# A change to a kernel

A Trainium2 kernel in Tile. Each change is traced through the code before it is run; then its result is given, and at the end why.

## The inputs

From the reference program:

~~~python
D_MODEL = 1024
BATCH = 1
SEQ = 1024
DEPTH = 1
N_HEADS = 8
HEAD_DIM = 64
ATTN_WIDTH = N_HEADS * HEAD_DIM
IDX_HEADS = 8
IDX_DIM = 64
TOPK_MAX = 256
Q_BLOCK = 128
CONV_CH = 512
CONV_WIDTH = 31
D_FF = -(-8 * D_MODEL // (3 * 256)) * 256
N_MOD = 6
EPS = 1e-6
kernel_name = "hybrid_dsa_conformer_gated_block"
_drawn_inputs = setup_inputs
def setup_inputs(seed: int = 0) -> dict:
    key = jax.random.key(seed)
    ks = jax.random.split(key, 20)
    n_in = sum(_in_split_sizes())
    def nrm(k, shape, fan_in, gain=1.0):
        return jax.random.normal(k, shape, jnp.float32) * (gain * fan_in ** -0.5)
    def gain_vec(k, shape):
        return 1.0 + 0.02 * jax.random.normal(k, shape, jnp.float32)
    def small(k, shape):
        return 0.02 * jax.random.normal(k, shape, jnp.float32)
    return {
        "x": jax.random.normal(ks[0], (BATCH, SEQ, D_MODEL), jnp.float32),
        "c": jax.random.normal(ks[1], (BATCH, D_MODEL), jnp.float32),
        "norm_mix_g": gain_vec(ks[2], (DEPTH, D_MODEL)),
        "w_in": nrm(ks[3], (DEPTH, D_MODEL, n_in), D_MODEL),
        "w_dw": nrm(ks[4], (DEPTH, CONV_WIDTH, 1, CONV_CH), CONV_WIDTH),
        "b_dw": small(ks[5], (DEPTH, CONV_CH)),
        "conv_ln_g": gain_vec(ks[6], (DEPTH, CONV_CH)),
        "conv_ln_b": small(ks[7], (DEPTH, CONV_CH)),
        "w_attn_proj": nrm(ks[8], (DEPTH, ATTN_WIDTH, D_MODEL), ATTN_WIDTH),
        "w_conv_proj": nrm(ks[9], (DEPTH, CONV_CH, D_MODEL), CONV_CH),
        "w_out": nrm(ks[10], (DEPTH, D_MODEL, D_MODEL), D_MODEL),
        "norm_ffn_g": gain_vec(ks[11], (DEPTH, D_MODEL)),
        "w_ffn_in": nrm(ks[12], (DEPTH, D_MODEL, 2 * D_FF), D_MODEL),
        "w_ffn_out": nrm(ks[13], (DEPTH, D_FF, D_MODEL), D_FF),
        "w_ada": nrm(ks[14], (DEPTH, D_MODEL, N_MOD * D_MODEL), D_MODEL, 0.5),
        "b_ada": small(ks[15], (DEPTH, N_MOD * D_MODEL)),
        "norm_final_g": gain_vec(ks[16], (D_MODEL,)),
    }
def setup_inputs(seed=0):
    import zlib
    import numpy as np
    out = dict(_drawn_inputs(seed))
    spreads = {}
    factors = {'norm_mix_g': 5.052,
     'b_dw': 8.0,
     'conv_ln_g': 24.801,
     'conv_ln_b': 25.67,
     'norm_ffn_g': 8.0,
     'norm_final_g': 8.029}
    for name, (base, spread) in spreads.items():
        noise = np.random.default_rng([zlib.crc32(name.encode()), seed]).standard_normal(out[name].shape)
        drawn = base * np.exp(spread * noise) if base else spread * noise
        out[name] = __import__('jax').numpy.asarray(drawn.astype(out[name].dtype))
    for name, factor in factors.items():
        out[name] = (out[name] * factor).astype(out[name].dtype)
    return out
~~~

## The kernel

This version passes the check below. Parts that the changes do not touch are left out, as marked.

~~~python
import itertools
import numpy as np
from collections import deque
from contextlib import ExitStack
import concourse.bass as bass
import concourse.tile as tile
from concourse import mybir
from concourse.masks import make_identity
from concourse._compat import with_exitstack
# ... lines 10 to 15 stand in the diff
DRAM = bass.MemoryType.DRAM
P = 128
S = 1024
D = 1024
KC = 8
NH = 8
TB = 8
DFF = 2816
NF = DFF // P
CW = 31
EPS = 1e-6
BIG = 1.0e30
TOPK = 256
RSQRT_MAGIC = float(0x5F3759DF)
C_Q, C_K, C_V, C_QI, C_KI = 0, 512, 1024, 1536, 2048
C_UA, C_UG, C_GA, C_GB = 2120, 2632, 3144, 4168
@with_exitstack
def block_kernel(ctx, tc, x, c, norm_mix_g, w_in, w_dw, b_dw, conv_ln_g, conv_ln_b, w_attn_proj,
                 w_conv_proj, w_out, norm_ffn_g, w_ffn_in, w_ffn_out, w_ada, b_ada, norm_final_g, out):
    nc = tc.nc
    v_ = nc.vector
    s_ = nc.scalar
    g_ = nc.gpsimd
    x = x[0]
    out = out[0]
    w_in = w_in[0]
    w_ffn_in = w_ffn_in[0]
    w_ffn_out = w_ffn_out[0]
    w_ada = w_ada[0]
    w_ap = w_attn_proj[0]
    w_cp = w_conv_proj[0]
    w_o = w_out[0]
    uid = [0]
    def nm(base):
        uid[0] += 1
        return f"{base}_{uid[0]}"
    cpool = ctx.enter_context(tc.tile_pool(name="cpool", bufs=1))
    wpool = ctx.enter_context(tc.tile_pool(name="wpool", bufs=2))
    hpool = ctx.enter_context(tc.tile_pool(name="hpool", bufs=2))
    ps1 = ctx.enter_context(tc.tile_pool(name="ps1", bufs=2, space=PSUM))
    dpool = ctx.enter_context(tc.tile_pool(name="dpool", bufs=1, space=DRAM))
    def pool(stack, name, side="left"):
        return stack.enter_context(tc.tile_pool(name=name, bufs=1, side=side, reuse_waits="tile"))
    def cst(shape, name, dt=F32):
        return cpool.tile(shape, dt, name=name, tag=name)
    def H(name):
        return hpool.tile([P, KC, 2, 512], F32R, name=nm(name), tag="H")
    def pj():
        return ps1.tile([P, 512], F32, name=nm("pj"), tag="pj", bufs=2)
    def pt():
        return ps1.tile([P, 512], F32, name=nm("pt"), tag="pt", bufs=2)
    def pv():
        return ps1.tile([P, 512], F32, name=nm("pv"), tag="pv", bufs=1)
    def qk():
        return ps1.tile([P, 512], F32, name=nm("qk"), tag="qk", bufs=3)
    def dram(name, shape):
        return dpool.tile(list(shape), F32, name=name, tag=name)
    ident = cst([P, P], "ident")
    make_identity(nc, ident)
    ones = cst([P, 1], "ones")
    g_.memset(ones, 1.0)
    def rsqrt(dst, src, n, scale):
        v = cpool.tile([P, n], F32, name=nm("rv"), tag=f"rv{n}", bufs=2)
        hv = cpool.tile([P, n], F32, name=nm("rh"), tag=f"rh{n}", bufs=2)
        tmp = cpool.tile([P, n], F32, name=nm("rs"), tag=f"rs{n}", bufs=2)
        v_.tensor_scalar(v, src, scale, EPS, op0=ALU.mult, op1=ALU.add)
        v_.tensor_scalar(dst.bitcast(I32), v.bitcast(I32), 1, None, op0=ALU.logical_shift_right)
        v_.tensor_scalar(hv, src, -0.5 * scale, -0.5 * EPS, op0=ALU.mult, op1=ALU.add)
        v_.tensor_scalar(dst.bitcast(I32), dst.bitcast(I32), -1.0, RSQRT_MAGIC, op0=ALU.mult, op1=ALU.add)
        for _ in range(3):
            if n == 1:
                v_.scalar_tensor_tensor(tmp, dst, hv, dst, op0=ALU.mult, op1=ALU.mult)
            else:
                v_.tensor_tensor(tmp, hv, dst, op=ALU.mult)
                v_.tensor_tensor(tmp, tmp, dst, op=ALU.mult)
            v_.scalar_tensor_tensor(dst, tmp, 1.5, dst, op0=ALU.add, op1=ALU.mult)
    def after(ins, prev):
        tc.add_manual_dep(ins.ins, prev.ins.name,
                          mybir.DependencyInfo(mybir.DependencyClass.NoSync, mybir.DependencyReason.DATA),
                          reason="order")
    lo_eng = [g_]
    def split_w(st, view, places=None, eng=None):
        hi, lo = places or [wpool.tile([P, 1024], F32R, name=nm(t), tag=t, bufs=2) for t in ("wh", "wl")]
# ... lines 99 to 101 left out
    def load_wcols(w, n0, m=P, nk=KC, places=None, st=None, eng=None):
        if st is None:
            st = wpool.tile([P, 1024], F32, name=nm("ws"), tag="ws", bufs=2)
# ... lines 105 to 124 left out
    cols = cst([P, nrow], "cols")
    dwc = cst([P, CW * 4], "dwc")
# ... lines 127 to 133 left out
    v_.tensor_scalar(ln_half, ln_half, 0.5, None, op0=ALU.mult)
# ... lines 135 to 137 left out
    cact = cst([P, KC], "cact")
    c_col = cols[:, off["c"] : off["c"] + KC]
    s_.activation(cact, c_col, AF.Tanh, scale=0.5)
    v_.scalar_tensor_tensor(cact, cact, 1.0, c_col, op0=ALU.add, op1=ALU.mult)
    v_.tensor_scalar(cact, cact, 0.5, None, op0=ALU.mult)
    mods = cst([P, 48], "mods")
    def norm_tiles(xt, junk):
        n = len(xt)
        ss = cpool.tile([P, n], F32, name=nm("ss"), tag=f"ss{n}", bufs=2)
        rst = cpool.tile([P, n], F32, name=nm("rst"), tag=f"rst{n}", bufs=2)
        for i, t in enumerate(xt):
            s_.activation(junk(i), t, AF.Square, accum_out=ss[:, i : i + 1])
        rsqrt(rst, ss, n, 1.0 / D)
        return rst
    def c_wide(pl):
        t = pl.tile([P, KC, 32], F32, name=nm("c32"), tag="c32", bufs=1)
        g_.memset(t, 0.0)
# ... lines 155 to 158 left out
    sG = cst([P, KC], "sG")
    first_w = []
    with tc.tile_pool(name="start", bufs=1) as st_pool:
        xs, pieces = [], []
        def T(name, tag, bufs, shape=(P, 1024)):
            return st_pool.tile(list(shape), F32, name=nm(name), tag=tag, bufs=bufs)
# ... lines 165 to 200 left out
        def prep_mod(q4):
# ... lines 202 to 215 left out
            ks = slice(2 * q4, 2 * q4 + 2)
# ... lines 217 to 238 left out
            prep_mod(q4)
            prep_h(q4, 0)
            prep_h(q4, 1)
            if q4:
                mm_first(2 * q4 - 2)
                mm_first(2 * q4 - 1)
        mm_first(6)
        mm_first(7)
    def hview(tiles, half, k):
        d = tiles[half][:, k] if not isinstance(tiles[half], list) else tiles[half][k]
        if isinstance(d, tuple):
            return d
        return d[:, 0, :], d[:, 1, :]
    def mm_block(w, rhs, evac, m=P, nk=KC, halves=(0, 1), bank=pj):
        wh, wl = w
        for half in halves:
            p_ = bank()
            for k in range(nk):
                hh, hl = hview(rhs, half, k)
                nc.tensor.matmul(p_[:m], wh[:, k, :], hh, start=(k == 0), stop=False)
                nc.tensor.matmul(p_[:m], wh[:, k, :], hl, start=False, stop=False)
                nc.tensor.matmul(p_[:m], wl[:, k, :], hh, start=False, stop=(k == nk - 1))
            evac(half, p_)
    def mm_steps(load, rhs, evac, m=P, nk=KC, side=0):
        wh, wl = load()
        for half in range(2):
            p_ = pj()
            for k in range(nk):
                hh, hl = hview(rhs, half, k)
                nc.tensor.matmul(p_[:m], wh[:, k, :], hh, start=(k == 0), stop=False)
                nc.tensor.matmul(p_[:m], wh[:, k, :], hl, start=False, stop=False)
                nc.tensor.matmul(p_[:m], wl[:, k, :], hh, start=False, stop=(k == nk - 1))
                if k == nk - 1:
                    evac(half, p_)
                yield
        run_side(side)
    def proj(n0, evac, m=P, side=0, places=None):
        return mm_steps(lambda: load_wcols(w_in, n0, m, places=places), h0, evac, m, side=side)
    fillq = deque()
    owed = [0.0]
    soon = []
    def step():
        if next(fillq[0], fillq) is fillq:
            fillq.popleft()
            return False
        for e in list(soon):
            e[0] -= 1
            if e[0] == 0:
                soon.remove(e)
                e[1]()
        return True
    def fill(n):
        owed[0] += n
        while owed[0] >= 1.0 and fillq:
            if step():
                owed[0] -= 1.0
        if not fillq:
            owed[0] = 0.0
    def drain(gen=None):
        while fillq and (gen is None or gen in fillq):
            step()
        while soon:
            soon.pop(0)[1]()
    def cyc(fs):
        i = 0
        while True:
            yield fs[i % len(fs)]()
            i += 1
    def hs(half):
        return slice(half * 512, half * 512 + 512)
    tstack, astack = ExitStack(), ExitStack()
    tpool = pool(tstack, "tpool")
    c32 = c_wide(tpool)
    apool = pool(astack, "apool", "right")
    def QT(name, shape=(P, 1024), dt=F32R):
        return tpool.tile(list(shape), dt, name=nm(name), tag="qt", bufs=12)
    def HT(name, tag, bufs):
        return tpool.tile([P, 512], F32, name=nm(name), tag=tag, bufs=bufs)
    PCOLS = {2: 768, 3: 512, 4: 640, 5: 768, 6: 896, 7: 1024}
    def PB(name, tb):
# ... lines 319 to 325 stand in the diff
        return dwc[:, j * 4 + cc : j * 4 + cc + 1]
    rows_d = {seg: dram(f"modrow{seg}", (KC, P)) for seg in (2, 5)}
    def rest_mod():
        for a in (2, 4):
            pm = pv()
            def load(k):
                ts = [AT("mst", t, (P, 1024), bufs=2 if t == "PT" else 1) for t in (("PT", "o"), ("PT", "cz"))[k % 2]]
                for i, t in enumerate(ts):
                    nc.sync.dma_start(t, w_ada[k * P : (k + 1) * P, (a + i) * D : (a + i + 1) * D])
                return ts
            ahead = [load(0), load(1)]
            yield
            yield
            for k in range(KC):
                ts = ahead.pop(0)
                for j in range(4):
                    nc.tensor.matmul(pm[32 * j : 32 * j + 32, :], c32[:, k, :], ts[j // 2][:, hs(j % 2)],
                                     start=(k == 0), stop=(k == KC - 1))
                if k + 2 < KC:
                    ahead.append(load(k + 2))
                yield
            r_ = HT("mr", "sg", 3)
            s_.activation(r_, pm, AF.Copy)
            yield
            pc = pt()
            for n in range(4):
                nc.tensor.transpose(pc[:, n * P : (n + 1) * P], r_[:, n * P : (n + 1) * P], ident)
            ms = slice(a * 8, a * 8 + 16)
            four = lambda t, o: t[:, o : o + 16].rearrange("p (j n) -> p j n", j=4)
            v_.tensor_tensor(four(mods, a * 8), pc.rearrange("p (n j z) -> p j n z", n=4, j=4)[:, :, :, 0],
                             four(cols, off["b_ada"] + a * 8), op=ALU.add)
            yield
        mrows.extend(rows_d)
    def mod_rows():
        for seg in mrows:
            pm = pt()
            nc.tensor.transpose(pm[:KC, :P], mods[:, seg * 8 : seg * 8 + 8], ident)
            r_ = HT("mrow", "sg", 3)[:KC, :P]
            s_.activation(r_, pm[:KC, :P], AF.Copy, scale=0.5 if seg == 2 else 1.0)
            nc.scalar.dma_start(rows_d[seg], r_)
    mrows = []
    def conv_pool(cc, z, y, lo, hi, prs, prev):
        after(g_.tensor_scalar(y[:, lo:hi], z[:, lo:hi], tap(cc, CW - 1), col("b_dw", cc), op0=ALU.mult, op1=ALU.add),
              prev)
        yield
        for sft in range(1, CW):
            a = max(lo, sft)
            pr = prs(sft)
            g_.tensor_scalar(pr[:, : hi - a], z[:, a - sft : hi - sft], tap(cc, CW - 1 - sft), 0.0,
                             op0=ALU.mult, op1=ALU.add)
            g_.tensor_tensor(y[:, a:hi], y[:, a:hi], pr[:, : hi - a], op=ALU.add)
            yield
        nc.sync.dma_start(y_d[cc][:, lo:hi], y[:, lo:hi])
        yield
    rest = rest_mod()
    def side_work():
        yield from rest
    sides = [side_work()]
    def run_side(n):
        for _ in range(n):
            next(sides[0], None)
    y_d = [dram(f"y{i}", (P, S)) for i in range(4)]
    z_d = [dram(f"z{i}", (P, S)) for i in range(4)]
    zs = []
    for cc in range(4):
        sg = [HT("usig", "sg", 3) for _ in range(2)]
        z = QT("z", dt=F32)
        def evac_g(half, p_):
            s_.activation(sg[half], p_, AF.Tanh, scale=0.5)
        def evac_a(half, p_):
            v_.scalar_tensor_tensor(z[:, hs(half)], sg[half], 1.0, p_, op0=ALU.add, op1=ALU.mult)
        if cc == 0:
            w_next = load_wcols(w_in, C_UG + P, places=[QT("wq") for _ in range(2)])
            for ev, pp in zip((evac_g, evac_a), first_p):
                for half in range(2):
                    ev(half, pp[half])
        else:
            for n0, ev in ((C_UG, evac_g), (C_UA, evac_a)):
                if cc == 1 and n0 == C_UG:
                    fillq.append(mm_steps(lambda: w_next, h0, ev, side=SU))
                else:
                    places = [QT("wq") for _ in range(2)] if cc == 1 else None
# ... lines 408 to 412 left out
    def conv_tiles(cc):
        z, y = AT("cz", "cz", (P, 1024)), AT("cy", "cy", (P, 1024))
        nc.sync.dma_start(z, z_d[cc])
        return z, y
    def dconv(cc, z, y, end=S, prev=None):
        first = v_.tensor_scalar(y[:, :end], z[:, :end], tap(cc, CW - 1), col("b_dw", cc), op0=ALU.mult, op1=ALU.add)
        if prev is not None:
            after(first, prev)
# ... lines 421 to 427 left out
    KHH = QT("KHH")
    KLL = QT("KLL")
    wiT = QT("wiT", (8, 1024), F32)
# ... lines 431 to 439 left out
    wi = cst([P, TB, 8], "wi")
    fillq.append(proj(C_KI, evac_ki, m=72, side=1))
    drain()
    def stack_q(half, p_, r, q, scale):
        sl = hs(half)
        o = 64 - r
        s_.activation(q[r : r + 64, sl], p_[r : r + 64, :], AF.Copy, scale=scale)
        v_.scalar_tensor_tensor(q[o : o + 64, sl], p_[r : r + 64, :], scale, q[r : r + 64, sl].bitcast(F32),
                                op0=ALU.mult, op1=ALU.subtract)
    def parts(L):
        return [(0, L)] if L <= 512 else [(0, L // 2), (L // 2, L)]
# ... lines 451 to 457 left out
    def proj_qi(jb):
        QSI[jb] = qs = [QT("QSI") for _ in range(2)]
# ... lines 460 to 464 left out
    sgb_d = [dram(f"sgb{i}", (P, S)) for i in range(KC)]
    o_d = [dram(f"o{i}", (P, S)) for i in range(4)]
    q_d = [dram(f"q{i}", (P, S)) for i in range(KC)]
    def gate(n0, dst, side=0):
        def evac(half, p_):
            sg = HT("gsig", "sg", 3)
            s_.activation(sg, p_, AF.Tanh, scale=0.5)
            nc.scalar.dma_start(dst[:, hs(half)], sg)
        return proj(n0, evac, side=side)
    QS, KH, KL, VT = {}, {}, {}, {}
    def proj_q(p):
        QS[p] = qs = [QT("QS") for _ in range(2)]
        def evac_q(half, p_):
            for a in range(2):
                stack_q(half, p_, a * 64, qs[a], 2.0 ** (2 * p + a - 2))
        yield from proj(C_Q + p * P, evac_q)
    def proj_k(p):
        KH[p], KL[p] = kh, kl = [[QT(n) for _ in range(2)] for n in ("KH", "KL")]
        def evac_k(half, p_):
            sl = hs(half)
            for a in range(2):
                r = a * 64
                hh, ll = kh[a], kl[a]
                s_.activation(hh[r : r + 64, sl], p_[r : r + 64, :], AF.Copy)
                v_.tensor_tensor(ll[r : r + 64, sl], p_[r : r + 64, :], hh[r : r + 64, sl].bitcast(F32),
                                 op=ALU.subtract)
                for t_ in (hh, ll):
                    nc.sync.dma_start(t_[64 - r : 128 - r, sl].bitcast(F32), t_[r : r + 64, sl].bitcast(F32))
        yield from proj(C_K + p * P, evac_k)
    def proj_v(p):
        VT[p] = vt = [QT("V", (P, 4, 2, 2, 64)) for _ in range(2)]
        v32s = []
        def evac_v(half, p_):
            v32 = HT("v32", "sg", 3)
            s_.activation(v32, p_, AF.Copy)
            v32s.append(v32)
        def turn(half):
            v32 = v32s[half]
            t_ = pt()
            for i in range(4):
                nc.tensor.transpose(t_[:, i * P : (i + 1) * P], v32[:, i * P : (i + 1) * P], ident)
            tv = t_.rearrange("p (c h d) -> p c h d", c=4, h=2)
            s_.activation(vt[half][:, :, :, 0, :], tv, AF.Copy)
            v_.tensor_tensor(vt[half][:, :, :, 1, :], tv, vt[half][:, :, :, 0, :].bitcast(F32), op=ALU.subtract)
        for i, _ in enumerate(proj(C_V + p * P, evac_v)):
            yield
            if i == KC + 3:
                turn(0)
        soon.append([6, lambda: turn(1)])
    def gb(n, side=0):
        return gate(C_GB + n * P, sgb_d[n], side)
    qis = [proj_qi(jb) for jb in range(4)]
    fillq += qis + [proj_q(0), proj_k(0), proj_v(0)]
    fillq += [gate(C_GA + n * P, sga_d[n], SB) for n in range(KC)] + [gb(n, SB) for n in range(4)]
    fill(8)
    p_ = pt()
    for tb in range(TB):
        nc.tensor.transpose(p_[:, tb * 8 : tb * 8 + 8], wiT[0:8, tb * P : (tb + 1) * P], ident[0:8, 0:8])
    v_.tensor_scalar(wi, p_[:, :64].rearrange("p (a b) -> p a b", b=8), 8.0 ** -0.5, None, op0=ALU.mult)
    for jb in range(4):
        drain(qis[jb])
        for tb in range(2, TB):
            L = (tb + 1) * P
            if tb % 2:
                run_side(SI)
            for a in range(2):
                j = jb * 2 + a
                r = PB("relu", tb)
                for t_, c0, c1 in qk_mm(QSI[jb][a], KHH, KLL, tb):
                    s_.activation(r[:, c0:c1], t_[:, : c1 - c0], AF.Relu, scale=64.0 ** -0.5)
                if j == 0:
                    v_.tensor_scalar(M[tb], r[:, :L], wi[:, tb, 0:1], None, op0=ALU.mult)
                else:
                    v_.scalar_tensor_tensor(M[tb], r[:, :L], wi[:, tb, j : j + 1], M[tb], op0=ALU.mult, op1=ALU.add)
                fill(RI)
    for tb in range(2, TB):
        dsl = M[tb][:, tb * P : (tb + 1) * P]
        last_m = g_.affine_select(dsl, dsl, pattern=[[-1, P]], compare_op=ALU.is_ge, fill=-BIG, base=0,
                                  channel_multiplier=1)
    for _ in rest:
# ... lines 545 to 562 stand in the diff
            pass
# ... lines 564 to 594 stand in the diff
        else:
# ... lines 596 to 632 stand in the diff
    def ln_load(half, i):
        yls[half, i] = yl = AT("yl", "yl", (P, 4, P)) if i % 2 else HT("yl", "sg", 3).rearrange("p (a b) -> p a b", a=4)
        tb = half * 4 + i
        for cc in range(4):
            nc.sync.dma_start(yl[:, cc, :], y_d[cc][:, tb * P : (tb + 1) * P])
    def ln_stats(half, i):
        if i == 0:
            zn[half] = [AT("zn", t, (P, 1024)) for t in ("cy", "cz")]
        yl = yls[half, i]
        t_ = pt()
        for cc in range(4):
            nc.tensor.transpose(t_[:, cc * P : (cc + 1) * P], yl[:, cc, :], ident)
        zv = zn[half][i // 2][:, (i % 2) * 512 : (i % 2) * 512 + 512]
        s_.activation(zv, t_, AF.Copy)
        st6 = cpool.tile([P, 6], F32, name=nm("st6"), tag="st6", bufs=2)
        mv = cpool.tile([P, 2], F32, name=nm("mv"), tag="mv", bufs=2)
        rs = cpool.tile([P, 1], F32, name=nm("rsd"), tag="rsd", bufs=2)
        v_.bn_stats(st6, zv)
        v_.bn_aggr(mv, st6)
        rsqrt(rs, mv[:, 1:2], 1, 1.0)
        v_.tensor_scalar(zv, zv, mv[:, 0:1], rs, op0=ALU.subtract, op1=ALU.mult)
    def ln_back(half, cc):
        t_ = pt()
        for i in range(4):
            o0 = (i % 2) * 512 + cc * P
            nc.tensor.transpose(t_[:, i * P : (i + 1) * P], zn[half][i // 2][:, o0 : o0 + P], ident)
        c32, th = HT("c32", "sg", 3), AT("th", "yl", (P, 512))
        s_.activation(c32, t_, AF.Identity, scale=col("ln_g", cc), bias=col("ln_b", cc))
        s_.activation(th, t_, AF.Tanh, scale=col("ln_g", cc), bias=col("ln_b", cc))
        v_.scalar_tensor_tensor(c32, th, 1.0, c32, op0=ALU.add, op1=ALU.mult)
        nc.scalar.dma_start(c_d[cc][:, hs(half)], c32)
    packs = ([[0], [1, 3], [2]], [[0], [1], [2], [3], [4], [5, 7], [6]])
    pairs = [{} for _ in range(4)]
    groups = [dict(p=p, a=a, half=half) for p in range(4) for a in range(2) for half in range(2)]
# ... lines 667 to 672 stand in the diff
            g_.memset(pair["sums"], 0.0)
        if "pr" not in g:
            if g["half"] == 0:
                t0, t1 = PB("P", 2), PB("P", 3)
                g["pr"] = {0: t0[:, 0:128], 1: t0[:, 128:384], 2: t0[:, 384:768], 3: t1}
            else:
                g["pr"] = {t: PB("P", t) for t in range(4, 8)}
        init = 3.0e38
        res = qk_mm(QS[p][a], KH[p][a], KL[p][a], tb)
        for i, (t_, c0, c1) in enumerate(res):
            m = pair["mins"][:, tb, a, i : i + 1]
            ttr = v_.tensor_tensor_reduce(t_[:, : c1 - c0], t_[:, : c1 - c0], M[tb][:, c0:c1],
                                          -(2.0 ** -(2 * p + a + 1)), init, op0=ALU.add, op1=ALU.min, accum_out=m)
            first_ttr.append(ttr)
            init = m
        for i, (t_, c0, c1) in enumerate(res):
            s_.activation(g["pr"][tb][:, c0:c1], t_[:, : c1 - c0], AF.Exp, scale=-1.0, bias=m,
                          accum_out=pair["sums"][:, tb, a, i : i + 1])
    def turn_pack(g, pk):
        t_ = pt()
        q0 = 0
        where = {}
        for cch in pk:
            where[cch] = q0
            for tb in range(g["half"] * 4, g["half"] * 4 + 4):
                if tb >= cch:
                    nc.tensor.transpose(t_[:, q0 : q0 + P], g["pr"][tb][:, cch * P : (cch + 1) * P], ident)
                    q0 += P
        PT = AT("PT", "PT", (P, 2, 512), F32R, 2)
        s_.activation(PT[:, 0, :q0], t_[:, :q0], AF.Copy)
        v_.tensor_tensor(PT[:, 1, :q0], t_[:, :q0], PT[:, 0, :q0].bitcast(F32), op=ALU.subtract)
        return PT, where
    def pv_pack(g, pk, PT, where):
        p, a, half, pair = g["p"], g["a"], g["half"], pairs[g["p"]]
        last = pk is packs[half][-1]
        if pk is packs[half][0]:
            g["acc"] = pv()
        acc = g["acc"]
        for cch in pk:
            n = min(4, half * 4 + 4 - cch) * P
            lhs = VT[p][cch // 4][:, cch % 4, a, :, :]
            for e in range(2):
                nc.tensor.matmul(acc[:, 512 - n :], lhs, PT[:, e, where[cch] : where[cch] + n],
                                 start=(cch == 0 and e == 0), stop=(last and cch == pk[-1] and e == 1))
        if last:
            r = a * 64
            if "o" not in pair:
                pair["o"] = AT("o", "o", (P, 1024))
            o = pair["o"]
            t2 = AT("osh", "osh", (P, 512))
            os = o[r : r + 64, hs(half)]
            s_.activation(t2[r : r + 64, :], acc[64 - r : 128 - r, :], AF.Copy)
            s_.activation(os, acc[r : r + 64, :], AF.Copy)
            v_.tensor_tensor(os, os, t2[r : r + 64, :], op=ALU.add)
    def pair_sums(p):
        inv = cpool.tile([P, TB, 2], F32, name=nm("inv"), tag="inv", bufs=2)
        sums = pairs[p]["sums"]
        v_.tensor_tensor(inv, sums[:, :, :, 0], sums[:, :, :, 1], op=ALU.add)
        v_.reciprocal(inv, inv)
        pairs[p]["invr"] = []
        for half in range(2):
            invr = HT("invr", "sg", 3) if half else AT("invr", "osh", (P, 512))
            v_.tensor_copy(invr.rearrange("p (t h d) -> p t h d", t=4, h=2),
                           inv[:, half * 4 : half * 4 + 4, :].unsqueeze(3).to_broadcast([P, 4, 2, 64]))
            pairs[p]["invr"].append(invr)
    def pair_end(p, half):
        o, invr = pairs[p]["o"], pairs[p]["invr"][half]
        t_ = pt()
        for i in range(4):
            nc.tensor.transpose(t_[:, i * P : (i + 1) * P], invr[:, i * P : (i + 1) * P], ident)
        v_.tensor_tensor(o[:, hs(half)], o[:, hs(half)], t_, op=ALU.mult)
        if p < 3 and half:
            nc.scalar.dma_start(o_d[p], o)
    mT = [None, None]
    cT = [[], []]
    def split_c(half, cc):
        if half and mT[1] is None:
            mT[1] = H("mT")
        cl = AT("cl", ("cy", "cz")[cc % 2], (P, 512))
        nc.sync.dma_start(cl, c_d[cc][:, hs(half)])
        if half:
            hi, lo = (mT[1][:, 2 * cc + e, 0, :] for e in range(2))
        else:
            d = QT("cT", (P, 2, 512))
            hi, lo = d[:, 0, :], d[:, 1, :]
        s_.activation(hi, cl, AF.Copy)
        v_.tensor_tensor(lo, cl, hi.bitcast(F32), op=ALU.subtract)
# ... lines 760 to 763 left out
    def conv_steps(n):
        if n == 0:
            mT[0] = H("mT")
        sgb = AT("sgb", ("cy", "cz")[n % 2], (P, 1024))
# ... lines 768 to 784 left out
        for at, f, half, gap in LN_AT:
            ln_at.setdefault((2, at + gap * i), []).append((f, half, i))
        ln_at[3, 1 + i] = [(split_2, 0, i)]
    def split_o(p, half, place):
# ... lines 789 to 793 left out
        if isinstance(place, str):
            d = AT("oT", place, (P, 2, 512), F32R, bufs=2 if place == "PT" else 1)
            hi, lo = d[:, 0, :], d[:, 1, :]
        else:
            hi, lo = (AT("oT", t, (P, 512), F32R) for t in place)
# ... lines 799 to 802 left out
    o_places = ["M7", ("M3", "M4"), ("M5", "M6"), ("P3", "P4"), "P7", ("P5", "P6"), "PT", "PT"]
    unit_at = ([2, 3, 4], [1, 2, 3, 4])
    held = deque()
    later = deque()
    point, rate = 0, 0.0
    def tick(p, weight=1):
        nonlocal point
        point += 1
        fill(rate * weight)
# ... lines 812 to 815 left out
    for tb in range(4):
        unit(groups[0], tb)
        fill(2)
    for gi, g in enumerate(groups):
        p, half = g["p"], g["half"]
        if g["a"] == 0 and half == 0:
# ... lines 822 to 825 left out
            if p == 0:
                z2, y2 = conv_tiles(2)
                sides[0] = itertools.chain(*(conv_pool(2, z2, y2, lo, lo + 512, lambda i: AT("pr", "yl", (P, 512)), last_m)
# ... lines 829 to 832 left out
        nxt = deque()
        if gi + 1 < len(groups):
# ... lines 835 to 837 left out
            nxt += [(g1, g1["half"] * 4 + i) for i in range(4)]
        npk = len(packs[half])
        for i, pk in enumerate(packs[half]):
            turned = turn_pack(g, pk)
            tick(p)
            while nxt and nxt[0][1] % 4 < unit_at[half][i]:
                unit(*nxt.popleft())
# ... lines 845 to 856 left out
    while held:
        fill(4)
        pv_pack(*held.popleft())
    while later:
        fill(4)
# ... lines 862 to 866 left out
    sF = cst([P, KC], "sF")
# ... lines 868 to 871 left out
    def load_wrows(w, k, hi, lo, grow):
        st = wpool.tile([P, 1024], F32, name=nm("ws"), tag="ws", bufs=2)
        nc.sync.dma_start(st, w[k * P : (k + 1) * P, :])
        after(v_.tensor_tensor(st, st, grow, op=ALU.mult), last_o[0])
        s_.activation(hi, st, AF.Copy)
        g_.tensor_tensor(lo, st, hi.bitcast(F32), op=ALU.subtract)
    def load_row(dst, seg):
        nc.sync.dma_start(dst, rows_d[seg].rearrange("a b -> (a b)").unsqueeze(0).to_broadcast([P, D]))
    def quarter(name):
        return gpool.tile([P, 4, 2, 512], F32R, name=nm(name), tag="qr", bufs=3)
    def E8(name, dt=F32R):
        return gpool.tile([P, 2, 1024], dt, name=nm(name), tag="e8", bufs=1)
    grow_m = AT("gm", "o", (P, 1024))
# ... lines 885 to 887 left out
    def load_ap(n):
        return load_wcols(w_ap, n * P, P, 4, st=None if n % 2 else AT("wsp", "P2", (P, 512)))
    w_next = load_ap(0)
    for n in range(KC):
        t_ = AT("sga", ("cy", "cz")[n % 2], (P, 1024))
        nc.sync.dma_start(t_, sga_d[n])
        sga = [t_[:, hs(half)] for half in range(2)]
        q = [AT("q", t, (P, 512)) for t in ("osh", "yl")]
# ... lines 896 to 907 left out
        if n == 7:
            wo[n] = [wpool.tile([P, 1024], F32R, name=nm(t), tag=t, bufs=2) for t in ("wh", "wl")]
# ... lines 910 to 920 left out
    def F4(name, shape=(P, 2, 512), dt=F32):
        return fpool.tile(list(shape), dt, name=nm(name), tag="f4", bufs=7)
    def mm_rows(dst, stat, w, first, last):
        sh, sl = stat
        for i, (a, b) in enumerate(((sh, w[0]), (sh, w[1]), (sl, w[0]))):
            for nh in range(2):
                nc.tensor.matmul(dst[nh], a, b[:, hs(nh)], start=(first and i == 0), stop=(last and i == 2))
    d_wo = cyc([qk, qk, qk, pj, pj])
    x2_d = [dram(f"x2{i}", (P, D)) for i in range(TB)]
# ... lines 930 to 940 left out
    def wo_turn(tb, xn):
        half, i = tb // 4, tb % 4
        h32 = F4("h32", (P, KC, P))
        for kk in range(2):
# ... lines 945 to 952 left out
            if half == 0:
                ks, ts_ = slice(kk * 4, kk * 4 + 4), slice(i * P, (i + 1) * P)
# ... lines 955 to 962 left out
    for tb in range(TB):
# ... lines 964 to 986 left out
    def stage_w(c0):
        st = wpool.tile([P, 1024], F32, name=nm("ws"), tag="ws", bufs=2)
        nc.sync.dma_start(st.rearrange("p (k m) -> p k m", m=P), w_ffn_in[:, c0 : c0 + P].rearrange("(k p) m -> p k m", p=P))
        return st[:, 0:512], st[:, 512:1024]
    def W2(name, tag):
        return wpool.tile([P, 2, 512], F32, name=nm(name), tag=tag, bufs=2)
# ... lines 993 to 995 left out
    def prod(bank, a, b, first=True):
        for k in range(4):
            ks = slice(k * P, (k + 1) * P)
            bh, bl = b[:, k, 0, :], b[:, k, 1, :]
            nc.tensor.matmul(bank, a[:, 0, ks], bh, start=(first and k == 0), stop=False, skip_group_check=True)
# ... lines 1001 to 1018 left out
        v_.tensor_tensor(e0, b, e1, op=ALU.add)
# ... lines 1020 to 1040 left out
        v_.tensor_tensor(g0, b, e1, op=ALU.add)
        b = next(d_ffn)
        prod(b, r["S3"], T3)
        v_.tensor_tensor(g1, b, g0, op=ALU.add)
        v_.tensor_tensor(e1, b, e1, op=ALU.add)
        b = next(d_ffn)
        prod(b, r["S4"], B22)
        v_.tensor_tensor(g0, b, g0, op=ALU.add)
        s_.activation(g0, g0, AF.Silu)
        v_.tensor_tensor(g1, g1, g0, op=ALU.mult)
        b = next(d_ffn)
        prod(b, r["A22"], T4)
        v_.tensor_tensor(e1, b, e1, op=ALU.add)
        v_.tensor_tensor(e0, e0, e1, op=ALU.mult)
# ... lines 1055 to 1062 left out
        v_.tensor_tensor(g0, w, g0, op=ALU.add)
        prod(u, r["S3"], T3, False)
        s_.activation(g1, u, AF.Copy)
        v_.tensor_tensor(g1, w, g1, op=ALU.add)
# ... lines 1067 to 1070 left out
        v_.tensor_tensor(g0, b, g0, op=ALU.add)
        s_.activation(g0, g0, AF.Silu)
        v_.tensor_tensor(g1, g1, g0, op=ALU.mult)
        prod(u, r["A22"], T4, False)
        v_.tensor_tensor(e0, u, e0, op=ALU.mult)
# ... lines 1076 to 1081 left out
        v_.tensor_tensor(s1, a21, a22, op=ALU.add)
        v_.tensor_tensor(s2, s1, a11, op=ALU.subtract)
        v_.tensor_tensor(s3, a11, a21, op=ALU.subtract)
        v_.tensor_tensor(s4, a12, s2, op=ALU.subtract)
# ... lines 1086 to 1094 left out
        v_.tensor_tensor(b11, b12, b11, op=ALU.subtract)
        v_.tensor_tensor(b12, b22, b12, op=ALU.subtract)
        v_.tensor_tensor(b22, b22, b11, op=ALU.subtract)
        v_.tensor_tensor(b21, b21, b22, op=ALU.subtract)
        for op, t in (("T1", b11), ("T3", b12), ("T2", b22), ("T4", b21)):
            nc.scalar.dma_start(tb_d[op][j], t)
    for n in range(NPRE):
        r = st_[n] = {}
        r["a"] = stage_w(order[n] * P)
        for i, nme in enumerate(("A11", "A12")):
            r[nme] = split_a(r["a"][i], g_)
# ... lines 1106 to 1110 left out
    def split_t(dst, src, ts_, eng):
        s_.activation(dst[:, :, 0, ts_], src, AF.Copy)
        t = eng.tensor_tensor(dst[:, :, 1, ts_], src, dst[:, :, 0, ts_].bitcast(F32), op=ALU.subtract)
        if eng is v_:
# ... lines 1115 to 1117 left out
    for i in range(4):
        ts_ = slice(i * P, (i + 1) * P)
        u, v = h2b[i][:, 0:4, :], h2b[i][:, 4:8, :]
        b11, b21 = ([h2a[:, o : o + 4, e, ts_].bitcast(F32) for e in range(2)] for o in (0, 4))
        split_t(B22, v, ts_, g_)
        split_t(T1, u, ts_, v_)
        t_op(v_.tensor_tensor(v, v, u, op=ALU.subtract))
        split_t(T2, v, ts_, v_)
        t_op(v_.tensor_tensor(u, v, b11[0], op=ALU.subtract))
        t_op(v_.tensor_tensor(u, u, b11[1], op=ALU.subtract))
        split_t(T3, u, ts_, g_)
        for e in range(2):
            t_op(v_.scalar_tensor_tensor(v, v, -1.0 if e == 0 else 1.0, b21[e], op0=ALU.mult, op1=ALU.add))
        split_t(T4, v, ts_, g_)
    def split_in(n, *names):
# ... lines 1133 to 1135 left out
        for nme in names:
# ... lines 1137 to 1140 left out
            r[nme] = split_a(src, g_ if n < NPRE and nme in ("S3", "S4", "A22") else v_)
    for n in range(NF):
        if n < NPRE:
            st_[n].pop("a")
# ... lines 1145 to 1183 left out
    def mm3(bank, hi, lo, i, first, last):
        ts_ = slice(i * P, (i + 1) * P)
        nc.tensor.matmul(bank, hi[:, 0, ts_], hi[:, 1, :], start=first, stop=False)
# ... lines 1187 to 1201 left out
    ssq = cst([P, TB, 2], "ssq")
    def sq(y, tb, nh, eng=None):
        jk = F4("jk", (P, 512))
        after(s_.activation(jk, y, AF.Square, accum_out=ssq[:, tb, nh : nh + 1]), last_hi[0])
        (eng or g_).tensor_tensor(y, y, gfin[:, hs(nh)], op=ALU.mult)
    def finish(tb0, n, ys, last=False, first=None):
        ss = cpool.tile([P, n], F32, name=nm("ssf"), tag=f"ss{n}", bufs=2)
        rs = cpool.tile([P, n], F32, name=nm("rsf"), tag=f"rst{n}", bufs=2)
        ins = v_.tensor_tensor(ss, ssq[:, tb0 : tb0 + n, 0], ssq[:, tb0 : tb0 + n, 1], op=ALU.add)
        if first:
            after(ins, first[0])
        rsqrt(rs, ss, n, 1.0 / D)
        for i in range(n):
            tb = tb0 + i
            for nh in range(2):
# ... lines 1217 to 1219 left out
                else:
                    s_.activation(y, y, AF.Copy, scale=rs[:, i : i + 1])
# ... lines 1222 to 1224 left out
    def gated(y, tb, nh):
        g_.tensor_tensor(y, y, gate_f[:, hs(nh)], op=ALU.mult)
        xr = F4("xr", (P, 512))
        nc.sync.dma_start(xr, x2_d[tb][:, hs(nh)])
        g_.tensor_tensor(y, y, xr, op=ALU.add)
# ... lines 1230 to 1241 left out
        v_.tensor_tensor(y, p[i], y, op=ALU.add)
# ... lines 1243 to 1280 left out
        v_.tensor_tensor(y, p[i], y, op=ALU.add)
# ... lines 1282 to 1285 left out
    def last_mm(bs):
        for j, (hi, lo) in enumerate(parts_):
# ... lines 1288 to 1298 left out
    finish(0, 4, [(s1b[:, i, :], e5[:, i, :]) for i in range(4)], first=last_y)
    last_mm((2,))
    last_evac(2)
    for i in range(2):
        finish(4 + i, 1, [(y21[i], y22[i])], first=last_y)
# ... lines 1304 to 1324 left out
~~~

## The check

Each version is built for the chip and then run in the instruction-level simulator with its race detector on. The run must end, and the outputs must be finite and agree with the reference within bounds. A version can fail by a data race, a semaphore race, a deadlock, NaN or inf, wrong values, a read of memory that it has not written, or a refusal by the build. The simulator fills memory that was never written with NaN and refuses most reads of bytes that still belong to an earlier tile. Tile gives a tile its slot at its first write; tiles of one tag take their slots in the order in which the code first writes them, while other ready work may be reordered; a deadlock over slots is found when the kernel is built.

## Change 1, to the kernel above

~~~diff
--- before.py
+++ after.py
@@ -10,6 +10,7 @@
 F32 = mybir.dt.float32
 F32R = mybir.dt.float32r
 I32 = mybir.dt.int32
+BF16 = mybir.dt.bfloat16
 AF = mybir.ActivationFunctionType
 ALU = mybir.AluOpType
 PSUM = bass.MemoryType.PSUM
@@ -319,7 +320,10 @@
         return apool.tile([P, PCOLS[tb]], F32, name=nm(name), tag=f"P{tb}", bufs=1)
     def AT(name, tag, shape, dt=F32, bufs=1):
         return apool.tile(list(shape), dt, name=nm(name), tag=tag, bufs=bufs)
-    M = [apool.tile([P, (tb + 1) * P], F32, name=f"M{tb}", tag=f"M{tb}") for tb in range(TB)]
+    MW = [apool.tile([P, max(tb + 1, tb // 6 * 8) * P], F32, name=f"M{tb}", tag=f"M{tb}") if tb else None
+          for tb in range(TB)]
+    M = [MW[tb][:, : (tb + 1) * P] if tb else MW[1][:, P : 2 * P] for tb in range(TB)]
+    g_.memset(MW[6][:, 7 * P :], -BIG)
     NEARLY, NPOOL, SU, SI, SB, RI = 2, 1, 2, 1, 3, 1.4
     RA, S3, SP = 42.0, 58, 2
     def tap(cc, j):
@@ -545,18 +549,15 @@
         pass
     DD = apool.tile([P, 1024], F32, name="DD", tag="cz", bufs=1)
     g_.iota(DD, pattern=[[1, 1024]], base=-896, channel_multiplier=-1, allow_small_or_imprecise_dtypes=True)
-    for tb in range(2):
-        L = (tb + 1) * P
-        v_.tensor_copy(M[tb], DD[:, (7 - tb) * P : 1024])
-        dsl = M[tb][:, tb * P : L]
-        g_.affine_select(dsl, dsl, pattern=[[-1, P]], compare_op=ALU.is_ge, fill=-BIG, base=0, channel_multiplier=1)
+    v_.tensor_copy(M[1], DD[:, 6 * P : 1024])
+    g_.affine_select(M[0], M[0], pattern=[[-1, P]], compare_op=ALU.is_ge, fill=-BIG, base=0, channel_multiplier=1)
     for cc in range(NEARLY):
         dconv(cc, zs[cc], AT("cy", "cy", (P, 1024)))
     drain()
     for _ in sides[0]:
         pass
     mod_rows()
-    gz, gy = (AT(t, "PT", (P, 1024), bufs=2) for t in ("gz", "gy"))
+    gz, gy = (QT(t, dt=F32) for t in ("gz", "gy"))
     nc.sync.dma_start(gz, z_d[3])
     for lo in (0, 512):
         for _ in conv_pool(3, gz, gy, lo, lo + 512, lambda i: AT("pr", ("osh", "yl")[i % 2], (P, 512)), last_m):
@@ -564,31 +565,28 @@
     blks = [2, 3, 4, 5, 6, 7]
     nb = len(blks)
     nd = 4
+    WIDE = 1024
+    BOUND = float(WIDE - 2 * TOPK + 1)
     F = [cst([P, nb], f"F{i}") for i in range(2)]
     cnt = cst([P, nb], "cnt")
     mk = cst([P, nb], "mk", I32)
     v_.memset(F[0], 0.0)
-    def count(i, op, thr):
+    def count(i, op, thr, each=0.0):
         tb = blks[i]
         jk = PB("jk", tb)
-        v_.tensor_scalar(jk[:, : (tb + 1) * P], M[tb], thr[:, i : i + 1], 0.0, op0=op, op1=ALU.add,
+        v_.tensor_scalar(jk[:, : (tb + 1) * P], M[tb], thr[:, i : i + 1], each, op0=op, op1=ALU.add,
                          accum_out=cnt[:, i : i + 1])
     cur = 0
     for it in range(32):
         bit = 31 - it
         mult = -1.0 if bit == 31 else float(2 ** bit)
         for i in range(nd, nb):
+            jk = apool.tile([P, WIDE], BF16, name=nm("jka"), tag=f"P{blks[i]}", bufs=1)
+            s_.activation(jk, MW[blks[i]], AF.Sign, scale=-1.0, bias=F[cur][:, i : i + 1], accum_out=cnt[:, i : i + 1])
+        for i in range(nd):
             L = (blks[i] + 1) * P
-            jk = PB("jka", blks[i])
-            s_.activation(jk[:, :L], M[blks[i]], AF.Sign, scale=-1.0, bias=F[cur][:, i : i + 1],
-                          accum_out=cnt[:, i : i + 1])
-        for i in range(nd):
-            count(i, ALU.is_ge, F[cur])
-        v_.tensor_scalar(mk[:, :nd], cnt[:, :nd], float(TOPK), mult, op0=ALU.is_lt, op1=ALU.mult)
-        for i in range(nd, nb):
-            L = (blks[i] + 1) * P
-            v_.tensor_scalar(mk[:, i : i + 1], cnt[:, i : i + 1], float(L - 2 * TOPK + 1), mult,
-                             op0=ALU.is_gt, op1=ALU.mult)
+            count(i, ALU.is_lt, F[cur], (BOUND + 0.5 + TOPK - 1 - L) / L)
+        v_.tensor_scalar(mk, cnt, BOUND, mult, op0=ALU.is_gt, op1=ALU.mult)
         f, n = F[cur].bitcast(I32), F[1 - cur].bitcast(I32)
         if bit > 0:
             v_.scalar_tensor_tensor(n, mk, 1 << (bit - 1), f, op0=ALU.bitwise_xor, op1=ALU.bitwise_xor)
@@ -596,37 +594,39 @@
             v_.tensor_tensor(n, mk, f, op=ALU.bitwise_xor)
         cur = 1 - cur
     V = F[cur]
-    nxt = cst([P, nb], "nxt")
+    least = cst([P, nb], "nxt")
     sel = cst([P, nb], "sel")
-    for i in range(nd, nb):
+    rem = cst([P, nb], "rem")
+    def settle():
+        for i in range(nd, nb):
+            tb = blks[i]
+            L = (tb + 1) * P
+            count(i, ALU.is_gt, V)
+            up, up2 = QT("up", dt=F32), QT("up2", dt=F32)
+            v_.tensor_scalar(up[:, :L], M[tb], V[:, i : i + 1], 2.0 * BIG, op0=ALU.is_le, op1=ALU.mult)
+            v_.tensor_tensor_reduce(up2[:, :L], up[:, :L], M[tb], 1.0, 3.0e38, op0=ALU.add, op1=ALU.min,
+                                    accum_out=least[:, i : i + 1])
+        tl = slice(nd, nb)
+        v_.tensor_scalar(sel[:, tl], cnt[:, tl], float(TOPK), None, op0=ALU.is_ge)
+        v_.tensor_tensor(least[:, tl], least[:, tl], sel[:, tl], op=ALU.mult)
+        v_.tensor_scalar(sel[:, tl], cnt[:, tl], float(TOPK), None, op0=ALU.is_lt)
+        v_.tensor_tensor(V[:, tl], V[:, tl], sel[:, tl], op=ALU.mult)
+        v_.tensor_tensor(V[:, tl], V[:, tl], least[:, tl], op=ALU.add)
+    def block_mask(i):
         tb = blks[i]
-        L = (tb + 1) * P
+        if i == nd:
+            settle()
         count(i, ALU.is_gt, V)
-        up = PB("up", tb)
-        up2 = AT("up2", "o", (P, 1024))
-        v_.tensor_scalar(up[:, :L], M[tb], V[:, i : i + 1], 2.0 * BIG, op0=ALU.is_le, op1=ALU.mult)
-        v_.tensor_tensor_reduce(up2[:, :L], up[:, :L], M[tb], 1.0, 3.0e38, op0=ALU.add, op1=ALU.min,
-                                accum_out=nxt[:, i : i + 1])
-    tl = slice(nd, nb)
-    v_.tensor_scalar(sel[:, tl], cnt[:, tl], float(TOPK), None, op0=ALU.is_ge)
-    v_.tensor_tensor(nxt[:, tl], nxt[:, tl], sel[:, tl], op=ALU.mult)
-    v_.tensor_scalar(sel[:, tl], cnt[:, tl], float(TOPK), None, op0=ALU.is_lt)
-    v_.tensor_tensor(V[:, tl], V[:, tl], sel[:, tl], op=ALU.mult)
-    v_.tensor_tensor(V[:, tl], V[:, tl], nxt[:, tl], op=ALU.add)
-    for i in range(nb):
-        count(i, ALU.is_gt, V)
-    rem = cst([P, nb], "rem")
-    v_.tensor_scalar(rem, cnt, float(-TOPK), None, op0=ALU.add)
-    for i, tb in enumerate(blks):
+        v_.tensor_scalar(rem[:, i : i + 1], cnt[:, i : i + 1], float(-TOPK), None, op0=ALU.add)
         L = (tb + 1) * P
         dv = DD[:, (7 - tb) * P : 1024]
-        eq = PB("eq", tb)
-        cum = AT("cum", "o", (P, 1024))
+        eq, cum = QT("eq", dt=F32), QT("cum", dt=F32)
         v_.tensor_scalar(eq[:, :L], M[tb], V[:, i : i + 1], -1.0, op0=ALU.is_equal, op1=ALU.mult)
         v_.tensor_tensor_scan(cum[:, :L], eq[:, :L], eq[:, :L], 0.0, op0=ALU.add, op1=ALU.min)
         v_.scalar_tensor_tensor(eq[:, :L], cum[:, :L], rem[:, i : i + 1], eq[:, :L], op0=ALU.is_ge, op1=ALU.mult)
         v_.scalar_tensor_tensor(eq[:, :L], M[tb], V[:, i : i + 1], eq[:, :L], op0=ALU.is_le, op1=ALU.add)
         v_.scalar_tensor_tensor(M[tb], eq[:, :L], -BIG, dv, op0=ALU.mult, op1=ALU.add)
+    masks = {tb: i for i, tb in enumerate(blks)}
     c_d = [dram(f"c{i}", (P, S)) for i in range(4)]
     zn = {}
     yls = {}
@@ -667,6 +667,8 @@
     first_ttr = []
     def unit(g, tb):
         p, a, pair = g["p"], g["a"], pairs[g["p"]]
+        if tb in masks:
+            block_mask(masks.pop(tb))
         if not pair:
             for n in ("sums", "mins"):
                 pair[n] = cpool.tile([P, TB, 2, 2], F32, name=nm(n), tag=n, bufs=2)
~~~

### Trace

1. The diff in order.
 - `BF16` is added.
 - `M` becomes views of `MW`: tag M0 goes and `M[0]` lies inside `MW[1]`. Tag M6 grows from 896 to 1024 columns, with a memset of its last 128.
 - The two-block diagonal loop becomes one copy and one `affine_select`.
 - `gz` and `gy` move from tag PT (apool) to tag qt (tpool, 12 slots).
 - The search counts with `is_lt`, an addend `each` and one `BOUND`. The Sign junk becomes bfloat16, 1024 wide, in tags P6 and P7.
 - The final threshold and mask code becomes `settle()` and `block_mask(i)`. Scratch `up`, `up2`, `eq` and `cum` move to qt, while `count` keeps its junk in tag `P{tb}`.
 - `unit` calls `block_mask` at the first visit of each tb from 2 to 7.

2. `MW` widths. For tb=1, max(2, 0) gives 256 columns. For tb=5, 5//6 is 0, so 768. For tb=6, max(7, 8) gives 1024. For tb=7, 1024. `M[0] = MW[1][:, 128:256]` and `M[1] = MW[1][:, :256]`. M0 gives back 512 bytes and M6 takes 512, so the printed apool sum does not move.

3. Does sharing M0 and M1 change values? The old `M[0]` was `DD[:, 896:1024]` with the triangle select; the old `M[1]` was `DD[:, 768:1024]` with the same select on its second 128 columns, which also come from `DD[:, 896:1024]`. The two 128-column blocks were equal. The new `v_.tensor_copy(M[1], DD[:, 6 * P : 1024])` followed by the select on `M[0]` yields both. No difference remains.

4. Is the pad of M6 right? `g_.memset(MW[6][:, 7 * P :], -BIG)` writes columns 896 to 1023. The index loop writes `M[6]`, columns 0 to 895, so the whole 1024 is written before Sign reads it. A pad element gives Sign(F + BIG) = +1, so block 6 gains 128. The old bound there was 896 - 512 + 1 = 385, and 385 + 128 = 513 = `BOUND`. Block 7 had 513 already. The values agree.

5. Do the vector blocks agree with the same bound? For tb=2, L=384, and the addend totals 513 + 0.5 + 255 - 384 = 384.5 over the row. The sum exceeds 513 when n_lt > 128.5, that is n_lt >= 129, so n_ge <= 255, which is the old `cnt < 256`. The margin of 0.5 is far above fp32 rounding of 384 additions near 500. This rests on op1 adding the scalar to each element, with the sum taken by the accumulator output. The Sign output is ±1 or 0, exact in bfloat16; `cnt` is fp32. The junk takes 2048 bytes in P6 (3584) and P7 (4096).

6. qt slots. At the masks, the tiles of pair 0 are live: QS 2, KH 2, KL 2, V 2, making 8. `gz` and `gy` make 10, and one `eq`/`cum` pair makes 12. `gz` and `gy` need only earlier work and the Pool convolution to be released, and each scratch pair ends within its own mask. The second pair waits for two qt slots, those of the first pair or of `gz` and `gy`, and no more. When pair 1's projections first write qt depends partly on lines 822-825, which are left out, so that part stays open.

7. Tag cz. `DD` holds the only cz slot, and `block_mask` now reads it up to tb=7, inside the gi=0 trip. `conv_tiles(2)` stands earlier in that trip and loads a new cz tile. Is that a cycle? The load waits for `DD`; `DD` waits for the masks of blocks 4 to 7, which read M, V, rem and qt scratch. None of those printed reads needs z2, and other ready work may pass the load. On the printed lines it delays only.

8. Tags P2 to P7, the junk of `count` inside `block_mask`. Slots are taken at first write and each tag has `bufs=1` through `PB`. The code runs `for tb in range(4): unit(groups[0], tb)`.
 - First trip, tb=0: `masks` holds 2 to 7, so no mask is made. `"pr" not in g` and half is 0, so `t0, t1 = PB("P", 2), PB("P", 3)` and `g["pr"] = {0: t0[:, 0:128], 1: t0[:, 128:384], 2: t0[:, 384:768], 3: t1}`. The Exp activation then writes `g["pr"][0]`, which is `t0[:, 0:128]`. So `t0` takes the single P2 slot.
 - Second trip, tb=1: Exp writes `t0[:, 128:384]`.
 - Third trip, tb=2: `block_mask(masks.pop(2))` runs with i=0, and `count(i, ALU.is_gt, V)` does `jk = PB("jk", 2)`, a new tile of tag P2, first written by this `tensor_scalar`.

9. Can that `jk` get a slot? It must wait until `t0` is released, after all accesses of `t0`. These include the third trip's own Exp into `t0[:, 384:768]`, and the transposes of `turn_pack(groups[0], ...)` over blocks 0 to 2. The Exp reads the bank written by `tensor_tensor_reduce(..., M[tb][:, c0:c1], ...)` with tb=2. That reads `M[2]` after `scalar_tensor_tensor(M[tb], eq..., -BIG, dv, ...)`. The mask needs `eq`, which needs `rem[:, 0:1]`, which needs `cnt[:, 0:1]`, which the same `count` instruction writes while it writes `jk`.
 The chain is: jk waits for t0; t0 waits for Exp of block 2; Exp waits for M[2]; M[2] waits for rem; rem waits for cnt; cnt waits for jk. It closes on itself.

10. Can an order of work avoid it? Could `jk` be placed before `t0`? Tiles of one tag are first written in code order, and `t0`'s first write, at tb=0, stands before. The search's own earlier P2 junk tiles are released before and do not help. In the code before the change every `count` ran before the first `unit`, so P2 was free of junk by then; moving the call into `unit` is what makes the two lifetimes overlap. Lines 812 to 815 are left out, but `block_mask` is a new name and the diff shows its only call in `unit`.

11. Other P tags. P3: `t1` is first written at tb=3, after `block_mask(1)` has used and left its junk, so it is clean. P4 to P7: `g["pr"] = {t: PB("P", t) ...}` creates the tiles at tb=4, but each takes its slot only at its own Exp, after that block's mask. For P6 and P7, `settle()` counts run before both Exps. Only P2 is caught, because `t0` packs three blocks in one tile.

12. Weighing. The arithmetic, the pad and the shared M0 hold up. The P2 cycle does not depend on timing: it stands on every schedule, and a slot deadlock is found when the kernel is built, before any value is computed. The forecast is a deadlock over the P2 slot, between `t0` and the `jk` of block 2.

Verdict before the run: it deadlocks (chance of passing: 4 in 100).

### Result

The version deadlocked.

~~~text
DeadlockException: Deadlock detected!
Tile sums_966_4984 (needed by I-4986, InstMemset from kernel.py::675) is waiting for a slot of tag 'sums' of pool 'cpool' (bufs=2); all of that tag's slots are held by sums_683_3652, sums_822_4280.
Tile cz_703_3734 (needed by I-3736, InstDMACopy from kernel.py::419) is waiting for a slot of tag 'cz' of pool 'apool' (bufs=1); all of that tag's slots are held by DD_1987.
Tile jk_695_3688 (needed by I-3689, InstTensorScalarPtr from kernel.py::577) is waiting for a slot of tag 'P2' of pool 'apool' (bufs=1); all of that tag's slots are held by P_685_3655.
Tile wh_778_4049 (needed by I-4051, InstActivation from kernel.py::100) is waiting for a slot of tag 'wh' of pool 'wpool' (bufs=2); all of that tag's slots are held by wh_691_3666, wh_737_3869.
Tile ws_858_4449 (needed by I-4450, InstDMACopy from kernel.py::107) is waiting for a slot of tag 'ws' of pool 'wpool' (bufs=2); all of that tag's slots are held by ws_777_4047, ws_812_4230.
Tile eq_709_3752 (needed by I-3754, InstTensorScalarPtr from kernel.py::624) is waiting for a slot of tag 'qt' of pool 'tpool' (bufs=12); all of that tag's slots are held by KH_316_1939, KH_317_1940, KL_318_1941, KL_319_1942, QS_280_1779, QS_281_1780, QS_688_3662, QS_689_3663, V_330_2175, V_331_2176, cum_697_3692, eq_696_3691.
If the tiles on a line above must be live at the same time, raise bufs= for their tag or give some of them another tag.
  line 1323, in kernel: with tile.TileContext(nc, **TCKW) as tc:
~~~

## Trying a fix

Steps 8 and 9 found it: jk_695 (I-3689, line 577) wants P2, held by P_685, which is t0. eq_709 waits behind eq_696 and cum_697, unfinished without rem. The mask's count needs junk outside the P tags; eq, overwritten next, serves without another slot.

~~~diff
--- before.py
+++ after.py
@@ -572,7 +572,8 @@
     mk = cst([P, nb], "mk", I32)
     v_.memset(F[0], 0.0)
-    def count(i, op, thr, each=0.0):
+    def count(i, op, thr, each=0.0, jk=None):
         tb = blks[i]
-        jk = PB("jk", tb)
+        if jk is None:
+            jk = PB("jk", tb)
         v_.tensor_scalar(jk[:, : (tb + 1) * P], M[tb], thr[:, i : i + 1], each, op0=op, op1=ALU.add,
                          accum_out=cnt[:, i : i + 1])
@@ -617,9 +618,9 @@
         if i == nd:
             settle()
-        count(i, ALU.is_gt, V)
+        eq, cum = QT("eq", dt=F32), QT("cum", dt=F32)
+        count(i, ALU.is_gt, V, jk=eq)
         v_.tensor_scalar(rem[:, i : i + 1], cnt[:, i : i + 1], float(-TOPK), None, op0=ALU.add)
         L = (tb + 1) * P
         dv = DD[:, (7 - tb) * P : 1024]
-        eq, cum = QT("eq", dt=F32), QT("cum", dt=F32)
         v_.tensor_scalar(eq[:, :L], M[tb], V[:, i : i + 1], -1.0, op0=ALU.is_equal, op1=ALU.mult)
         v_.tensor_tensor_scan(cum[:, :L], eq[:, :L], eq[:, :L], 0.0, op0=ALU.add, op1=ALU.min)
~~~

No mask count writes a P tag once t0 is live; settle's junk in P6 and P7 precedes their Exps. Pair 0 with QS_688 and QS_689 holds ten qt slots, leaving two for eq and cum. The chief risk is pair 1's KH and KL entering qt before the mask of block 7, which left-out lines decide; they likely come later. cz then only waits for DD. Chance of passing: 80 in 100.

The patched version produced NaN or inf.

~~~text
NonfiniteError: F0_3192 has 128 nonfinite elements, 100%
~~~

### A second try, on top of the first

No slot deadlock is reported; a second fault, which the first hid, now shows. The message names F0: 128 elements, all nonfinite, the size of one threshold column. Trace step 5 rested on `each` being added per element. If it enters once or not at all, the sum for L=384 is at most 384 plus about 1.0, and for L=512 at most 512.5, so neither exceeds `BOUND`, 513. No bit is ever taken back: the threshold goes 0x40000000, 0x60000000, and at it=7 the write to F[0] makes 0x7F800000, infinity, read at it=8. The opposite failure would reach NaN in F[1] first. The line that passes the divided addend to `count` set it off. The whole offset must reach `cnt` whatever the accumulator does with that scalar, so a separate add supplies it.

~~~diff
--- before.py
+++ after.py
@@ -572,9 +572,9 @@
     mk = cst([P, nb], "mk", I32)
     v_.memset(F[0], 0.0)
-    def count(i, op, thr, each=0.0, jk=None):
+    def count(i, op, thr, jk=None):
         tb = blks[i]
         if jk is None:
             jk = PB("jk", tb)
-        v_.tensor_scalar(jk[:, : (tb + 1) * P], M[tb], thr[:, i : i + 1], each, op0=op, op1=ALU.add,
+        v_.tensor_scalar(jk[:, : (tb + 1) * P], M[tb], thr[:, i : i + 1], 0.0, op0=op, op1=ALU.add,
                          accum_out=cnt[:, i : i + 1])
     cur = 0
@@ -587,5 +587,6 @@
         for i in range(nd):
             L = (blks[i] + 1) * P
-            count(i, ALU.is_lt, F[cur], (BOUND + 0.5 + TOPK - 1 - L) / L)
+            count(i, ALU.is_lt, F[cur])
+            v_.tensor_scalar(cnt[:, i : i + 1], cnt[:, i : i + 1], BOUND + 0.5 + TOPK - 1 - L, None, op0=ALU.add)
         v_.tensor_scalar(mk, cnt, BOUND, mult, op0=ALU.is_gt, op1=ALU.mult)
         f, n = F[cur].bitcast(I32), F[1 - cur].bitcast(I32)
~~~

The accumulator again starts from 0.0, as in the version that passed. Then cnt is n_lt + 768.5 - L, exact in fp32, and exceeds 513 exactly when n_ge is at most 255, for all four vector blocks. Blocks 6 and 7 keep their Sign sums and bound. No tile is added, so slots and space stay. What remains is a later fault that the infinite threshold stopped the run from reaching, in the moved masks or the padded blocks. Chance of passing: 88 in 100.

The patched version passed the check.

The runs bear out each repair. With the first patch the version builds and the deadlock is gone; the second patch changes only how the offset reaches `cnt`, and the check passes (no chip ran the patched version). It cures them rather than quieting the check. Given up are the offset folded into `count`, now four separate adds per search step, and the mask junk's own slot: that count waits for `eq` in qt. Whether the old scalar entered once or not at all stays open.

## Why change 1 failed

With `bufs=1`, one tile holds a tag's slot until its last use; work feeding that use cannot need a later tile of the tag. Running the mask counts before any `unit` had kept P2 free.

The second fault has its own rule: in this accumulating `tensor_scalar` the second scalar is not added per element. The old `0.0` hid that, and the old test of the vector blocks, `cnt` below `TOPK`, needed no offset.

On a chip. The build stops while the instructions are being ordered, so no program exists and nothing reaches a chip.

The trace in hindsight. The forecast of a deadlock was right, by the right cause: steps 8 and 9.

Step 5 is false where it "rests on op1 adding the scalar to each element" and says "The sum exceeds 513 when n_lt > 128.5". The second run contradicts it. Blocks 2 and 3 could never pass 513; for tb=4 the sum could pass it only from about 513 smaller elements, where 385 was meant. Step 12's "The arithmetic, the pad and the shared M0 hold up" is false as to the arithmetic.

Step 6's open doubt: QS_688 and QS_689, likely pair 1's, already held two qt slots, yet the patched version builds with the scratch there. Step 7's reading of cz as a delay held: `DD` keeps its slot and the patched version passes.

To carry over. When work that takes scratch from a shared tag moves to a later place, check whether a tile of that tag is already written there and waits for the moved work's result. For an accumulating `tensor_scalar`, check how the second scalar enters the sum before folding an offset into it.
